# A change to a kernel

A Trainium2 kernel in raw Bass. Each change is traced through the code before it is run; then its result is given, and at the end why.

## The inputs

From the reference program:

~~~python
D_MODEL = 1024
BATCH = 1
SEQ = 1024
DEPTH = 2
DEC_BATCH = 1
DEC_SEQ = 1024
PAST_LEN = 128
N_GROUPS = 4
GROUP_W = D_MODEL // N_GROUPS
HEAD_DIM = 64
CONV_A_W = 3
MLA_HEADS = GROUP_W // HEAD_DIM
MLA_NOPE = 64
MLA_ROPE = 32
MLA_V = GROUP_W // MLA_HEADS
MLA_Q_RANK = 3 * D_MODEL // 16
MLA_KV_RANK = D_MODEL // 8
ROPE_THETA = 10000.0
CONV_C_W = 31
SWA_HEADS = GROUP_W // HEAD_DIM
SWA_KV_HEADS = 2
SWA_G = SWA_HEADS // SWA_KV_HEADS
WINDOW = 128
BLOCK = 128
N_BUCKETS = 32
MAX_DIST = 128
EPS = 1e-6
NEG = -1e30
IN_SIZES = (
    GROUP_W, GROUP_W, GROUP_W, GROUP_W,
    MLA_Q_RANK, MLA_KV_RANK, MLA_ROPE, GROUP_W,
    GROUP_W, GROUP_W, GROUP_W,
    SWA_HEADS * HEAD_DIM, SWA_KV_HEADS * HEAD_DIM,
    SWA_KV_HEADS * HEAD_DIM, GROUP_W,
)
IN_WIDTH = sum(IN_SIZES)
kernel_name = "hybrid_parallel_group_encoder"
_drawn_inputs = setup_inputs
def setup_inputs(seed: int = 0) -> dict:
    key = jax.random.key(seed)
    ks = jax.random.split(key, 20)
    f = jnp.float32
    nrm = lambda k, shape, sc: jax.random.normal(k, shape, f) * sc
    return {
        "x_prompt": jax.random.normal(ks[0], (BATCH, SEQ, D_MODEL), f),
        "x_sample": jax.random.normal(ks[1], (DEC_BATCH, DEC_SEQ, D_MODEL), f),
        "g_pre": 1.0 + nrm(ks[2], (DEPTH, D_MODEL), 0.01),
        "g_post": 1.0 + nrm(ks[3], (DEPTH, D_MODEL), 0.01),
        "w_in": nrm(ks[4], (DEPTH, D_MODEL, IN_WIDTH), D_MODEL ** -0.5),
        "w_out": nrm(ks[5], (DEPTH, N_GROUPS * GROUP_W, D_MODEL), (N_GROUPS * GROUP_W) ** -0.5),
        "conv_a_w": nrm(ks[6], (DEPTH, CONV_A_W, GROUP_W), CONV_A_W ** -0.5),
        "conv_a_b": nrm(ks[7], (DEPTH, GROUP_W), 0.01),
        "mla_g_q": 1.0 + nrm(ks[8], (DEPTH, MLA_Q_RANK), 0.01),
        "mla_w_q_up": nrm(ks[9], (DEPTH, MLA_Q_RANK, MLA_HEADS * (MLA_NOPE + MLA_ROPE)), MLA_Q_RANK ** -0.5),
        "mla_g_kv": 1.0 + nrm(ks[10], (DEPTH, MLA_KV_RANK), 0.01),
        "mla_w_kv_up": nrm(ks[11], (DEPTH, MLA_KV_RANK, MLA_HEADS * (MLA_NOPE + MLA_V)), MLA_KV_RANK ** -0.5),
        "conf_w_dw": nrm(ks[12], (DEPTH, CONV_C_W, GROUP_W), CONV_C_W ** -0.5),
        "conf_b_dw": nrm(ks[13], (DEPTH, GROUP_W), 0.01),
        "conf_ln_g": 1.0 + nrm(ks[14], (DEPTH, GROUP_W), 0.01),
        "conf_ln_b": nrm(ks[15], (DEPTH, GROUP_W), 0.01),
        "conf_w_pw": nrm(ks[16], (DEPTH, GROUP_W, GROUP_W), GROUP_W ** -0.5),
        "swa_sink": nrm(ks[17], (DEPTH, SWA_HEADS), 0.5),
        "rel_bias": nrm(ks[18], (N_BUCKETS, SWA_HEADS), 0.5),
    }
def setup_inputs(seed=0):
    import zlib
    import numpy as np
    out = dict(_drawn_inputs(seed))
    spreads = {}
    factors = {'g_post': 5.161,
     'conv_a_b': 5.527,
     'mla_g_q': 8.0,
     'mla_g_kv': 8.0,
     'conf_b_dw': 4.748,
     'conf_ln_g': 7.963,
     'conf_ln_b': 8.0,
     'swa_sink': 64.0}
    for name, (base, spread) in spreads.items():
        noise = np.random.default_rng([zlib.crc32(name.encode()), seed]).standard_normal(out[name].shape)
        drawn = base * np.exp(spread * noise) if base else spread * noise
        out[name] = __import__('jax').numpy.asarray(drawn.astype(out[name].dtype))
    for name, factor in factors.items():
        out[name] = (out[name] * factor).astype(out[name].dtype)
    return out
~~~

## The kernel

This version passes the check below. Parts that the changes do not touch are left out, as marked.

~~~python
import math
from contextlib import ExitStack
import numpy as np
import concourse.bass as bass
from concourse import mybir
F32 = mybir.dt.float32
F32R = mybir.dt.float32r
ACT = mybir.ActivationFunctionType
ALU = mybir.AluOpType
AX = mybir.AxisListType
P = 128
D = 1024
T = 1024
L = 2
S = 2
KD = D // P
NT = T // P
HALF = 512
GW = D // 4
HD = 64
HEADS = GW // HD
NOPE, ROPE = 64, 32
QR, KVR = 3 * D // 16, D // 8
TAPS_A, TAPS_C = 3, 31
PAD_C = (TAPS_C - 1) // 2
BUCKETS, WINDOW, MAX_DIST = 32, 128, 128
EPS = 1e-6
NEG = -1e30
EARLY = 4
B_SCALE = (NOPE + ROPE) ** -0.5
D_SCALE = HD ** -0.5
CHUNKS = ["dq0", "dq1", "dk", "dv", "dg0", "dg1",
# ... lines 33 to 35 left out
C = {name: n for n, name in enumerate(CHUNKS)}
NC = len(CHUNKS)
LATER = ["pw0", "pw1", "bcast_kv", "dv_t", "bv0", "bv1", "rope", "rope_sw",
# ... lines 39 to 41 left out
RAW = CHUNKS[:16] + ["w_pw"] + CHUNKS[16:] + ["w_q", "w_kv"] + [f"w_out{k}" for k in range(KD)]
POS = {name: n for n, name in enumerate(RAW)}
RAWS = 3
STATS = 3
XS = 4
XP = 2
TH = ["dg0", "dg1", "cvb0", "cvb1", "cg0", "cg1", "ag0", "ag1", "bg0", "cz0", "cz1", "bg1"]
TH = {name: n + 1 for n, name in enumerate(TH)}
CAT = {"ag0": 0, "ag1": 1, "bg0": 2, "bg1": 3, "cg0": 4, "cg1": 5, "dg0": 6, "dg1": 7}
P_AW, P_AB = 0, 2 * TAPS_A
P_CW = P_AB + 2
P_CB = P_CW + 2 * TAPS_C
P_LG, P_LB = P_CB + 2, P_CB + 4
P_GQ, P_GKV = P_CB + 6, P_CB + 8
P_SINK = P_GKV + 1
P_N = P_SINK + HEADS
NB = HEADS * NT
W_OUT_AT = {NB * 5 // 8 + 2 * k: k for k in range(EARLY)}
class Chain:
    def __init__(self, eng, sem):
        self.eng, self.sem, self.n = eng, sem, 0
    def add(self, ins):
        self.n += 1
        ins.then_inc(self.sem, 1)
        return self.n
    def wait(self, n=None):
        n = self.n if n is None else n
        if n > 0:
            self.eng.wait_ge(self.sem, n)
def build(nc, x, w_in, w_out, w_q, w_kv, w_pw, par, g_pre, g_post, rel_bias, onehot, band, rope, y):
    with ExitStack() as ctx:
        base = nc.sbuf_base
        top = [(base + 63) // 64 * 64]
        def region(kb):
            at = top[0]
            top[0] += int(kb * 1024)
            assert top[0] <= nc.sbuf_usable_end, (top[0], nc.sbuf_usable_end)
            return at
        def at(name, shape, dt, addr):
            return nc.alloc_sbuf_tensor_at(name, shape, dt, offset=addr)
        def sem(name):
            return ctx.enter_context(nc.semaphore(name))
# ... lines 84 to 94 left out
        r_pw = region(4)
# ... lines 96 to 98 left out
        K = 1024
# ... lines 100 to 105 left out
        Pd = at("Pd", [P, 2, 2, 384], F32, r_big + 40 * K)
# ... lines 107 to 127 left out
        UP = T + 2 * PAD_C + 2
# ... lines 129 to 142 left out
        small = [r_small]
        def sm(name, cols, dt=F32, rows=P):
            t = at(name, [rows, cols], dt, small[0])
            small[0] += (4 * cols + 31) // 32 * 32
            assert small[0] <= top[0]
            return t
        ident = sm("ident", P)
# ... lines 150 to 159 left out
        rsq = sm("rsq", NT)
        ngs = sm("ngs", HEADS)
        oss = sm("oss", NT)
        ors = sm("ors", NT)
        dmx = sm("dmx", 4)
        dnm = sm("dnm", 4)
        des = sm("des", 4)
        dsm = sm("dsm", 4)
        dex = sm("dex", 4)
        drc = sm("drc", 4)
        bmx = sm("bmx", NB)
        bnb = sm("bnb", NB)
        bsm = sm("bsm", NB)
        brc = sm("brc", NB)
        tmpD = at("tmpD", [P, 2, P], F32, r_pw)
        tmpB = at("tmpB", [P, 2, 256], F32, r_pw)
        rbB = at("rbB", [P, 2, 256], F32, r_pw + 2 * K)
        junk = at("junk", [P, D], F32, r_b + 8 * K)
        oh = at("oh", [BUCKETS, 512], F32, r_cat)
        rb = at("rb", [BUCKETS, HEADS], F32, r_cat + 2 * K)
        bandT = at("bandT", [HEADS, 512], F32, r_cat + 4 * K)
        bvec = at("bvec", [HEADS, 512], F32, r_cat + 6 * K)
        ps = ctx.enter_context(nc.psum_tensor("ps", [P, 8, 512], F32))
        vec_dram = nc.dram_tensor("bias_by_distance", (HEADS, P, 512), F32, kind="Internal")
        p_ld, p_st, p_rd, p_id, p_mm, p_bv = (sem(n) for n in ("p_ld", "p_st", "p_rd", "p_id", "p_mm", "p_bv"))
        with nc.Block() as block:
            @block.gpsimd
            def _(pool):
                pool.memset(ident[:, :], 0.0).then_inc(p_id, 1)
                pool.memset(ones[:, :], 1.0)
                pool.memset(expo[:, :], -0.5)
                pool.wait_ge(p_id, 1)
                pool.affine_select(out=ident[:, :], in_=ident[:, :], compare_op=ALU.not_equal, fill=1.0,
                                   base=0, pattern=[[-1, P]], channel_multiplier=1).then_inc(p_id, 1)
            @block.sync
            def _(sp):
# ... lines 196 to 199 left out
                sp.wait_ge(p_bv, 1)
                sp.dma_start(vec_dram.ap(), bvec[:, :].unsqueeze(1).broadcast_to([HEADS, P, 512])).then_inc(p_st, 16)
                sp.wait_ge(p_st, 16)
                sp.dma_start(bias[:, :, :], bass.AP(vec_dram, P - 1, [[511, P], [512 * P, HEADS], [1, 384]])
                             ).then_inc(p_rd, 16)
                for n in range(XP):
                    sp.dma_start(xp[:, n, :], x[0, n * P:(n + 1) * P, :]).then_inc(p_rd, 16)
                sp.dma_start(gpre[:, :], g_pre[0:1].broadcast_to([P, D])).then_inc(p_rd, 16)
                for i in range(RAWS):
                    sp.dma_start(raw[:, i, :], w_in[0, i]).then_inc(p_rd, 16)
# ... lines 210 to 212 left out
            def _(pe):
                pe.wait_ge(p_ld, 48)
                pe.matmul(ps[0:HEADS, 0, :], rb[:, :], oh[:, :], start=True, stop=True).then_inc(p_mm, 1)
            @block.vector
            def _(dve):
                dve.wait_ge(p_mm, 1)
                dve.tensor_tensor(bvec[:, :], ps[0:HEADS, 0, :], bandT[:, :], ALU.add).then_inc(p_bv, 1)
        names = ("next_ld gpost_ld sq_ok rs_ok xn_ok xt_ok hhi hlo whi wlo ch_done th_ok th_used "
                 "pads_ok own_dve own_act own_pool conv_own conv_ok st_cp mcol_ok xc_ok xsq_ok cvar_ok crs_ok y_ok "
                 "chi_ok clo_ok st_b bsq_ok bstat_ok brs_ok dst_hi dst_lo vd_hi vd_lo lat_hi lat_lo kr_ok "
                 "ke_hi ke_lo ko_ok zero_ok ds_mm ds_ok dm_ok de_ok dr_ok dp_ok dt_mm dpt_hi dpt_lo do_mm do_tmp do_ok "
                 "rbc_ok vb_hi vb_lo qr_ok qr_hi qr_lo kt_ok k_hi k_lo q_hi q_lo qrope_ok "
                 "bs_mm bm_ok be_ok br_ok bt_mm bpt_hi bpt_lo bo_mm bo_tmp bo_ok "
                 "chi2 clo2 o_mm osq_ok ovar_ok ors_ok o1_ok o2_ok "
                 "free0 free1").split()
        q = {n: sem(n) for n in names}
        x_ld = [sem(f"x_ld{i}") for i in range(XS)]
        y_st = [sem(f"y_st{i}") for i in range(XS)]
        w_ld = [sem(f"w_ld{i}") for i in range(RAWS)]
        per_pass = list(q.values()) + x_ld + y_st + w_ld
# ... lines 233 to 243 left out
        def x_tile(n):
            return xp[:, n, :] if n < XP else xs[:, (n - XP) % XS, :]
        def x_landed(n):
            return x_ld[(n - XP) % XS], 16 * ((n - XP) // XS + 1)
        def residual_landed(n):
            before = len([m for m in range(XP, NT) if (m - XP) % XS == n % XS])
            return x_ld[n % XS], 16 * (before + n // XS + 1)
        def free_at(name):
            s_, value = read_by[name]
            return q[s_], value
        def pair(c):
            return ps[:, 2 * (c % 2):2 * (c % 2) + 2, :].rearrange("p b n -> p (b n)")
        def chunk_ps(name):
            return pair(C[name])
        def keys(n):
            k0, k1 = max(0, n - 1), min(NT - 1, n + 1)
            return k0, k1 - k0 + 1, (k0 - n + 1) * P
        DU = [(n, kv) for n in range(NT) for kv in range(2)]
        CONV_STEPS = {C["cg0"] + i: t for i, t in enumerate(
            np.array_split(np.arange(TAPS_C), C["bq0"] - C["cg0"]))}
        with nc.Fori(0, L) as layer:
          with nc.Fori(0, S) as seq:
            with nc.Block() as block:
                @block.sync
                def _(sp):
                    lay = bass.ds(layer, 1)
                    sq_ = bass.ds(seq, 1)
                    def load_g(src, s_):
                        sp.dma_start(gvec[:, :], src[lay].broadcast_to([P, D])).then_inc(s_, 16)
                    def load_x(src, n, slot):
                        sp.dma_start(xs[:, slot, :], src[sq_, n * P:(n + 1) * P, :]
                                     .rearrange("o p d -> (o p) d")).then_inc(x_ld[slot], 16)
                    def load_norm(src):
                        for n in range(XP, NT):
                            if n >= XP + XS:
                                sp.wait_ge(q["xt_ok"], n - XS + 1)
                            load_x(src, n, (n - XP) % XS)
                    def prefetch(src, seq_, lay_):
                        for n in range(XP):
                            sp.dma_start(xp[:, n, :], src[seq_, n * P:(n + 1) * P, :].rearrange("o p d -> (o p) d")
                                         ).then_inc(q["next_ld"], 16)
                        sp.dma_start(gpre[:, :], g_pre[lay_].broadcast_to([P, D])).then_inc(q["next_ld"], 16)
                        for i in range(RAWS):
                            sp.dma_start(raw[:, i, :], w_in[lay_, i].rearrange("o p n -> (o p) n")
                                         ).then_inc(q["next_ld"], 16)
                        sp.dma_start(parT[:, :], par[lay_].rearrange("o p c -> (o p) c")).then_inc(q["next_ld"], 16)
# ... lines 290 to 313 left out
                    def residual(src):
                        for n in range(NT):
                            if n < XS:
                                sp.wait_ge(q["bs_mm"], NB)
                            else:
                                sp.wait_ge(y_st[n % XS], 16)
                            load_x(src, n, n % XS)
                            if n >= 1:
                                store(n - 1)
                    def store(n):
                        sp.wait_ge(q["o2_ok"], n + 1)
                        sp.dma_start(y[sq_, n * P:(n + 1) * P, :].rearrange("o p d -> (o p) d"),
                                     xs[:, n % XS, :]).then_inc(y_st[n % XS], 16)
# ... lines 327 to 343 left out
                def _(pe):
                    mm, tr = pe.matmul, pe.transpose
                    three = ((0, 0), (0, 1), (1, 0))
                    def x_transpose(n):
                        pe.wait_ge(q["xn_ok"], n + 1)
                        if n >= 2:
                            pe.wait_ge(q["hlo"], n - 1)
                        b = 4 + 2 * (n % 2)
                        for k in range(KD):
                            last = tr(ps[:, b + k // 4, k % 4 * P:(k % 4 + 1) * P],
                                      x_tile(n)[:, k * P:(k + 1) * P], ident[:, :])
                        last.then_inc(q["xt_ok"], 1)
                    def wait_pair(c):
                        if c >= 2:
                            pe.wait_ge(*free_at(by_number[c - 2]))
# ... lines 359 to 371 left out
                    def column_sums(bank, col, parts):
                        for n in range(NT):
                            for j, t in enumerate(parts):
                                last = mm(ps[:, bank, col + n:col + n + 1], t[:, n * P:(n + 1) * P],
                                          ones[0:t.shape[0], 0:1], start=(j == 0), stop=(j == len(parts) - 1))
                        return last
                    def spread(dst, src):
                        for n in range(NT):
                            last = tr(dst[:, n * P:(n + 1) * P], src[:, n:n + 1].broadcast_to([P, P]),
                                      ident[:, :])
                        return last
# ... lines 383 to 414 left out
                    for m in range(2):
# ... lines 416 to 425 left out
                        last.then_inc(q["ch_done"], 1)
                    pe.wait_ge(q["brs_ok"], 1)
                    wait_pair(C["bcast_kv"])
                    spread(chunk_ps("bcast_kv"), brs[:, NT:2 * NT]).then_inc(q["ch_done"], 1)
# ... lines 430 to 434 left out
                    def d_scores(u):
                        n, kv = DU[u]
                        k0, nk, _ = keys(n)
                        if u >= 2:
                            pe.wait_ge(q["ds_ok"], u - 1)
                        else:
                            pe.wait_ge(*free_at(("dv_t", "bcast_kv")[u]))
                        for g in range(2):
                            for part in range(2):
                                last = mm(ps[:, 2 * (u % 2) + g, 0:nk * P],
                                          Qst[:, 2 * kv + g, n * P:(n + 1) * P],
                                          Kst[:, kv, part, k0 * P:(k0 + nk) * P],
                                          start=(part == 0), stop=(part == 1))
                        last.then_inc(q["ds_mm"], 1)
                    def d_transpose(u):
                        n, kv = DU[u]
                        _, nk, _ = keys(n)
                        pe.wait_ge(q["dp_ok"], u + 1)
                        if u >= 1:
                            pe.wait_ge(q["dpt_lo"], u)
                        else:
                            pe.wait_ge(q["y_ok"], 2)
                        for b in range(nk):
                            for g in range(2):
                                last = tr(bank45[:, (2 * b + g) * P:(2 * b + g + 1) * P],
                                          Pd[:, u % 2, g, b * P:(b + 1) * P], ident[:, :])
                        last.then_inc(q["dt_mm"], 1)
                    def d_out(u):
                        n, kv = DU[u]
                        k0, nk, _ = keys(n)
                        pe.wait_ge(q["dpt_lo"], u + 1)
                        if u >= 2:
                            pe.wait_ge(q["do_ok"], u - 1)
                        for b in range(nk):
                            for part in range(2):
                                last = mm(ps[:, 6 + u % 2, 0:2 * P], Vd[:, k0 + b, kv, :, :],
                                          PTd[:, u % 2, part, b * 2 * P:(b + 1) * 2 * P],
                                          start=(b == 0 and part == 0), stop=(b == nk - 1 and part == 1))
                        last.then_inc(q["do_mm"], 1)
                    pe.wait_ge(q["dst_lo"], 8)
                    pe.wait_ge(q["vd_lo"], 1)
                    pe.wait_ge(q["bstat_ok"], 3)
                    NU = len(DU)
# ... lines 478 to 485 left out
                    for c, t0 in (("bv0", 0), ("bv1", NT // 2)):
                        pe.wait_ge(q["ds_ok"], NU)
                        wait_pair(C[c])
                        for i in range(NT // 2):
# ... lines 490 to 494 left out
                    def q_up(name, col):
                        c = C[name]
                        for kt, rows in ((0, P), (1, QR - P)):
                            for a, b in three:
                                for h in range(2):
                                    last = mm(ps[:, 2 * (c % 2) + h, :], wup[0:rows, a, kt, col:col + P],
                                              qlR[0:rows, kt, b, h * HALF:(h + 1) * HALF],
                                              start=(kt == 0 and (a, b) == (0, 0)),
                                              stop=(kt == 1 and (a, b) == (1, 0)))
                        last.then_inc(q["ch_done"], 1)
# ... lines 505 to 540 left out
                    def b_transpose(u):
                        pe.wait_ge(q["be_ok"], u + 1)
                        for half in range(2):
                            if u >= 1:
                                pe.wait_ge(q["bpt_lo"], 2 * u + half - 1)
                            else:
                                pe.wait_ge(q["dpt_lo"], NU)
                            for k in range(NT // 2):
                                col = half * HALF + k * P
                                last = tr(ps[:, 4 + half, k * P:(k + 1) * P], Pb[:, u % 2, col:col + P], ident[:, :])
                            last.then_inc(q["bt_mm"], 1)
# ... lines 552 to 596 left out
                def _(pool):
                    own = Chain(pool, q["own_pool"])
                    def rsqrt(dst, src, signal):
                        pool.tensor_tensor(dst, src, expo[:, 0:src.shape[1]], ALU.pow).then_inc(signal, 1)
                    for n in range(NT):
                        pool.wait_ge(q["sq_ok"], n + 1)
                        own.add(pool.tensor_scalar(ss[:, n:n + 1], ss[:, n:n + 1], 1.0 / D, EPS, ALU.mult, ALU.add))
                        own.wait()
                        rsqrt(rs[:, n:n + 1], ss[:, n:n + 1], q["rs_ok"])
                    pool.wait_ge(q["cvar_ok"], 1)
                    rsqrt(crs[:, :], cvar[:, :], q["crs_ok"])
                    pool.wait_ge(q["bstat_ok"], 3)
                    own.add(pool.tensor_tensor(brs[:, 0:NT], bvar[:, 0:NT], expo[:, :], ALU.pow))
                    rsqrt(brs[:, NT:2 * NT], bvar[:, 2 * NT:3 * NT], q["brs_ok"])
                    own.wait()
                    pool.tensor_scalar(rsq[:, :], brs[:, 0:NT], B_SCALE, None, ALU.mult).then_inc(q["brs_ok"], 1)
                    for u, (n, kv) in enumerate(DU):
                        _, nk, _ = keys(n)
                        pool.wait_ge(q["dr_ok"], u + 1)
                        pool.tensor_scalar(Pd[:, u % 2, 0, 0:nk * P], Pd[:, u % 2, 0, 0:nk * P],
                                           drc[:, 2 * (u % 2):2 * (u % 2) + 1], None, ALU.mult)
                        pool.tensor_scalar(Pd[:, u % 2, 1, 0:nk * P], Pd[:, u % 2, 1, 0:nk * P],
                                           drc[:, 2 * (u % 2) + 1:2 * (u % 2) + 2], None,
                                           ALU.mult).then_inc(q["dp_ok"], 1)
                    for n in range(NT):
                        pool.wait_ge(q["ovar_ok"], n + 1)
                        rsqrt(ors[:, n:n + 1], oss[:, n:n + 1], q["ors_ok"])
                @block.scalar
                def _(act):
                    own = Chain(act, q["own_act"])
                    bank45 = ps[:, 4:6, :].rearrange("p b n -> p (b n)")
                    def square_x(n):
                        if n >= XP:
                            act.wait_ge(*x_landed(n))
                        if n >= 1:
                            act.wait_ge(q["sq_ok"], n)
                        act.activation(junk[:, :], x_tile(n), ACT.Square,
                                       accum_out=ss[:, n:n + 1]).then_inc(q["sq_ok"], 1)
                    def h_hi(n):
                        act.wait_ge(q["xt_ok"], n + 1)
                        b = 4 + 2 * (n % 2)
                        act.activation(hT[:, 0, :, n * P:(n + 1) * P],
                                       ps[:, b:b + 2, :].rearrange("p b (k t) -> p (b k) t", t=P),
                                       ACT.Copy).then_inc(q["hhi"], 1)
                    def split_hi(name):
                        i = POS[name]
# ... lines 643 to 656 left out
                        else:
# ... lines 658 to 660 left out
                            dst = woR[int(name[5:])][:, 0, :]
                        act.activation(dst, src, ACT.Copy).then_inc(q["whi"], 1)
                    def tanh_half(name, src):
                        n = TH[name]
                        if n > 1:
                            act.wait_ge(q["th_used"], n - 1)
                        return act.activation(th[:, :], src, ACT.Tanh, scale=0.5).then_inc(q["th_ok"], 1)
# ... lines 668 to 688 left out
                    def b_square(j):
                        rows = (P, QR - P, P)[j]
                        act.wait_ge(*free_at(("bq0", "bq1", "bkv")[j]))
                        if j:
                            act.wait_ge(q["st_b"], j)
                        act.activation(aC[0:rows, :], rawB[0:rows, j, :], ACT.Square).then_inc(q["bsq_ok"], 1)
# ... lines 695 to 703 left out
                    for c, name in enumerate(CHUNKS):
# ... lines 705 to 717 left out
                        if name == "bg0":
# ... lines 719 to 721 left out
                            for j in range(2):
                                act.wait_ge(q["th_used"], TH[f"cz{j}"])
                                if j == 0:
                                    act.wait_ge(q["st_cp"], 3)
                                act.activation(cHi[:, j, :], accC[:, j, :], ACT.Copy).then_inc(q["chi_ok"], 1)
                    act.wait_ge(q["ch_done"], NC)
                    for j, rows, dst in ((0, P, qlR[:, 0, 0, :]), (1, QR - P, qlR[0:QR - P, 1, 0, :]), (2, P, kvR[:, 0, :])):
                        act.activation(dst, rawB[0:rows, j, :], ACT.Copy,
                                       scale=parT[0:rows, P_GQ + j:P_GQ + j + 1]).then_inc(q["lat_hi"], 1)
                    for h in range(HEADS):
                        r = HD * (h % 2)
                        act.activation(Qst[r:r + HD, h, :], rawD[r:r + HD, h // 2, :], ACT.Copy).then_inc(q["dst_hi"], 1)
                    for kv in range(2):
                        r = HD * kv
                        for r2 in range(0, P, HD):
                            act.activation(Kst[r2:r2 + HD, kv, 0, :], rawD[r:r + HD, 2, :], ACT.Copy).then_inc(q["dst_hi"], 1)
                    act.wait_ge(q["ch_done"], C["bcast_kv"] + 1)
                    act.activation(rbc[:, :], chunk_ps("bcast_kv"), ACT.Copy).then_inc(free_at("bcast_kv")[0], 1)
                    act.wait_ge(q["ch_done"], C["dv_t"] + 1)
                    act.activation(Vd[:, :, :, 0, :], chunk_ps("dv_t").rearrange("p (t v d) -> p t v d", t=NT, v=2),
                                   ACT.Copy).then_inc(q["vd_hi"], 1)
                    act.wait_ge(q["kr_ok"], 1)
                    act.wait_ge(q["dst_lo"], 8)
                    act.activation(Ke[HD:HD + ROPE, 0, :], rawB[HD:HD + ROPE, 1, :], ACT.Copy).then_inc(q["ke_hi"], 1)
                    act.wait_ge(q["ke_lo"], 1)
                    act.activation(Ko[ROPE:2 * ROPE, :, :], Ke[HD:HD + ROPE, :, :].bitcast(F32), ACT.Copy).then_inc(q["ko_ok"], 1)
                    act.wait_ge(q["lat_lo"], 3)
                    split_hi("w_q")
                    split_hi("w_kv")
                    def d_exp(u):
                        n, kv = DU[u]
                        _, nk, _ = keys(n)
                        s2 = 2 * (u % 2)
                        act.wait_ge(q["dm_ok"], u + 1)
                        for g in range(2):
                            act.activation(Pd[:, u % 2, g, 0:nk * P], Pd[:, u % 2, g, 0:nk * P], ACT.Exp,
                                           bias=dnm[:, s2 + g:s2 + g + 1], accum_out=dsm[:, s2 + g:s2 + g + 1])
                        act.activation(dex[:, s2:s2 + 2], des[:, s2:s2 + 2], ACT.Exp).then_inc(q["de_ok"], 1)
                    def d_hi(u):
                        n, kv = DU[u]
                        _, nk, _ = keys(n)
                        act.wait_ge(q["dt_mm"], u + 1)
                        if u >= 2:
                            act.wait_ge(q["do_mm"], u - 1)
                        act.activation(PTd[:, u % 2, 0, 0:nk * 2 * P], bank45[:, 0:nk * 2 * P], ACT.Copy).then_inc(q["dpt_hi"], 1)
                    def d_half(u):
                        act.wait_ge(q["do_mm"], u + 1)
                        if u == 0:
                            act.wait_ge(q["ch_done"], C["pw1"] + 1)
                        if u >= 2:
                            act.wait_ge(q["do_ok"], u - 1)
                        b = ps[:, 6 + u % 2, :]
                        act.activation(tmpD[0:HD, u % 2, :], b[HD:P, 0:P], ACT.Copy)
                        act.activation(tmpD[HD:P, u % 2, :], b[0:HD, P:2 * P], ACT.Copy).then_inc(q["do_tmp"], 1)
                    NU = len(DU)
                    for i in range(NU + 3):
                        if i < NU:
                            d_exp(i)
                        if 1 <= i <= NU:
                            d_hi(i - 1)
                        if 2 <= i <= NU + 1:
                            d_half(i - 2)
                    for n in range(NT):
                        name = ("bv0", "bv1")[2 * n // NT]
                        i = n % (NT // 2)
                        if i == 0:
                            act.wait_ge(q["ch_done"], C[name] + 1)
                        act.activation(Vb[:, n, :, 0, :], chunk_ps(name)[:, i * GW:(i + 1) * GW]
                                       .rearrange("p (h d) -> p h d", d=HD), ACT.Copy,
                                       scale=brs[:, NT + n:NT + n + 1]).then_inc(q["vb_hi"], 1)
                    act.wait_ge(q["qr_ok"], 1)
                    act.activation(qrR[:, 0, :], qrF[:, 0, :], ACT.Copy).then_inc(q["qr_hi"], 1)
                    def head_hi(p):
                        act.wait_ge(q["kt_ok"], p + 1)
                        act.activation(Ke[0:HD, 0, :], krt[0:HD, :], ACT.Copy).then_inc(q["k_hi"], 1)
                        act.activation(Ko[HD:P, 0, :], krt[HD:P, :], ACT.Copy).then_inc(q["k_hi"], 1)
                        name = f"bqn{p}"
                        act.wait_ge(q["ch_done"], C[name] + 1)
                        act.activation(Qe[0:HD, 0, :], chunk_ps(name)[0:HD, :], ACT.Copy).then_inc(q["q_hi"], 1)
                        act.activation(Qo[HD:P, 0, :], chunk_ps(name)[HD:P, :], ACT.Copy).then_inc(q["q_hi"], 1)
                    def b_exp(u):
                        act.wait_ge(q["bm_ok"], u + 1)
                        if u >= 2:
                            act.wait_ge(q["bt_mm"], 2 * u - 2)
                        elif u == 0:
                            act.wait_ge(q["qr_lo"], 1)
                        act.activation(Pb[:, u % 2, :], pair(u), ACT.Exp, bias=bnb[:, u:u + 1],
                                       scale=rsq[:, u % NT:u % NT + 1], accum_out=bsm[:, u:u + 1]).then_inc(q["be_ok"], 1)
                    def b_hi(u):
                        w = u // 2
                        if w >= 2:
                            act.wait_ge(q["bo_mm"], w - 1)
                        for half in range(2):
                            act.wait_ge(q["bt_mm"], 2 * u + half + 1)
                            act.activation(PTb[:, w % 2, 0, half * NT // 2:(half + 1) * NT // 2, u % 2 * P:(u % 2 + 1) * P],
                                           ps[:, 4 + half, :].rearrange("p (k t) -> p k t", t=P), ACT.Copy
                                           ).then_inc(q["bpt_hi"], 1)
                    def b_half(w):
                        h = 2 * w // NT
                        act.wait_ge(q["bo_mm"], w + 1)
                        if w >= 2:
                            act.wait_ge(q["bo_ok"], w - 1)
                        r, o = ((0, HD), (HD, 0))[h % 2]
                        b = ps[:, 6 + w % 2, :]
                        act.activation(tmpB[r:r + HD, w % 2, :], b[o:o + HD, 0:256], ACT.Copy)
                        act.activation(rbB[r:r + HD, w % 2, :], b[r:r + HD, 256:512], ACT.Copy).then_inc(q["bo_tmp"], 1)
                    def cat_hi(n):
                        if n >= 2:
                            act.wait_ge(q["o_mm"], n - 1)
                        act.activation(catR[:, n % 2, 0, :, :], cat[:, :, n * P:(n + 1) * P], ACT.Copy).then_inc(q["chi2"], 1)
                    head_hi(0)
                    for i in range(NB + 4):
# ... lines 834 to 859 left out
                def _(dve):
# ... lines 861 to 864 left out
                    def minus(dst, a, hi):
                        return tt(dst, a, hi.bitcast(F32), ALU.subtract)
                    def norm_x(n):
                        dve.wait_ge(q["rs_ok"], n + 1)
                        stt(x_tile(n), x_tile(n), rs[:, n:n + 1], gpre[:, :],
                            ALU.mult, ALU.mult).then_inc(q["xn_ok"], 1)
                    def h_lo(n):
                        dve.wait_ge(q["hhi"], n + 1)
                        b = 4 + 2 * (n % 2)
                        minus(hT[:, 1, :, n * P:(n + 1) * P],
                              ps[:, b:b + 2, :].rearrange("p b (k t) -> p (b k) t", t=P),
                              hT[:, 0, :, n * P:(n + 1) * P]).then_inc(q["hlo"], 1)
# ... lines 877 to 892 left out
                    def gate(name):
                        dve.wait_ge(q["th_ok"], TH[name])
                        stt(cat[:, CAT[name], :], th[:, :], 1.0, chunk_ps(name), ALU.add, ALU.mult
                            ).then_inc(q["th_used"], 1)
# ... lines 897 to 927 left out
                    def conv_taps(taps):
                        for t in taps:
                            for j in range(2):
                                w = parT[:, P_CW + TAPS_C * j + int(t):P_CW + TAPS_C * j + int(t) + 1]
                                if t == 0:
                                    conv.add(ts(accC[:, j, :], uC[:, j, 0:T], w, None, ALU.mult))
                                else:
                                    conv.wait(conv.n - 1)
                                    conv.add(stt(accC[:, j, :], uC[:, j, int(t):int(t) + T], w, accC[:, j, :],
                                                 ALU.mult, ALU.add))
# ... lines 938 to 1015 left out
                    own.add(tt(rawB[k_r, 1, :], rawB[k_r, 1, :], ropeT[k_r, 0, :], ALU.mult))
                    own.wait()
                    tt(rawB[k_r, 1, :], rawB[k_r, 1, :], krt[k_r, :], ALU.add).then_inc(q["kr_ok"], 1)
                    for h in range(HEADS):
                        r = HD * (h % 2)
# ... lines 1021 to 1023 left out
                    for kv in range(2):
                        r = HD * kv
                        for r2 in range(0, P, HD):
                            minus(Kst[r2:r2 + HD, kv, 1, :], rawD[r:r + HD, 2, :], Kst[r:r + HD, kv, 0, :]).then_inc(q["dst_lo"], 1)
                    dve.wait_ge(q["vd_hi"], 1)
                    minus(Vd[:, :, :, 1, :], chunk_ps("dv_t").rearrange("p (t v d) -> p t v d", t=NT, v=2),
                          Vd[:, :, :, 0, :]).then_inc(q["vd_lo"], 1)
                    dve.wait_ge(q["ke_hi"], 1)
                    minus(Ke[k_r, 1, :], rawB[k_r, 1, :], Ke[k_r, 0, :]).then_inc(q["ke_lo"], 1)
                    dve.memset(Ko[0:ROPE, :, :].bitcast(F32), 0.0).then_inc(q["zero_ok"], 1)
                    dve.memset(Qo[0:ROPE, :, :].bitcast(F32), 0.0).then_inc(q["zero_ok"], 1)
                    split_lo("w_q")
                    split_lo("w_kv")
                    def d_max(u):
                        n, kv = DU[u]
                        k0, nk, b0 = keys(n)
                        s2 = 2 * (u % 2)
                        dve.wait_ge(q["ds_mm"], u + 1)
                        if u >= 2:
                            dve.wait_ge(q["dt_mm"], u - 1)
                        stt(Pd[:, u % 2, :, 0:nk * P], ps[:, s2:s2 + 2, 0:nk * P], D_SCALE,
                            bias[:, 2 * kv:2 * kv + 2, b0:b0 + nk * P], ALU.mult, ALU.add).then_inc(q["ds_ok"], 1)
                        dve.wait_ge(q["ds_ok"], u + 1)
                        own.add(dve.tensor_reduce(dmx[:, s2:s2 + 2], Pd[:, u % 2, :, 0:nk * P], AX.X, ALU.max))
                        own.wait()
                        own.add(stt(dnm[:, s2:s2 + 2], dmx[:, s2:s2 + 2], -1.0, ngs[:, 2 * kv:2 * kv + 2], ALU.mult, ALU.min))
                        own.wait()
                        tt(des[:, s2:s2 + 2], dnm[:, s2:s2 + 2], parT[:, P_SINK + 2 * kv:P_SINK + 2 * kv + 2],
                           ALU.add).then_inc(q["dm_ok"], 1)
                    def d_recip(u):
                        s2 = 2 * (u % 2)
                        dve.wait_ge(q["de_ok"], u + 1)
                        own.add(tt(dsm[:, s2:s2 + 2], dsm[:, s2:s2 + 2], dex[:, s2:s2 + 2], ALU.add))
                        own.wait()
                        dve.reciprocal(drc[:, s2:s2 + 2], dsm[:, s2:s2 + 2]).then_inc(q["dr_ok"], 1)
                    def d_lo(u):
                        n, kv = DU[u]
                        _, nk, _ = keys(n)
                        dve.wait_ge(q["dpt_hi"], u + 1)
                        minus(PTd[:, u % 2, 1, 0:nk * 2 * P], bank45[:, 0:nk * 2 * P],
                              PTd[:, u % 2, 0, 0:nk * 2 * P]).then_inc(q["dpt_lo"], 1)
                    def d_combine(u):
                        n, kv = DU[u]
                        dve.wait_ge(q["do_tmp"], u + 1)
                        b, t = ps[:, 6 + u % 2, :], tmpD[:, u % 2, :]
                        own.add(tt(t[0:HD, :], b[0:HD, 0:P], t[0:HD, :], ALU.add))
                        own.add(tt(t[HD:P, :], b[HD:P, P:2 * P], t[HD:P, :], ALU.add))
                        own.wait()
                        y_ = cat[:, 6 + kv, n * P:(n + 1) * P]
                        stt(y_, t, 0.5, y_, ALU.mult, ALU.mult).then_inc(q["do_ok"], 1)
                    NU = len(DU)
                    for i in range(NU + 3):
                        if i < NU:
                            d_max(i)
                        if 1 <= i <= NU:
                            d_lo_u = i - 1
                        if i < NU:
                            d_recip(i)
                        if 1 <= i <= NU:
                            d_lo(d_lo_u)
                        if 2 <= i <= NU + 1:
                            d_combine(i - 2)
                    for n in range(NT):
                        name = ("bv0", "bv1")[2 * n // NT]
                        i = n % (NT // 2)
                        dve.wait_ge(q["vb_hi"], (n | 1) + 1)
                        stt(Vb[:, n, :, 1, :], chunk_ps(name)[:, i * GW:(i + 1) * GW].rearrange("p (h d) -> p h d", d=HD),
                                brs[:, NT + n:NT + n + 1], Vb[:, n, :, 0, :].bitcast(F32), ALU.mult, ALU.subtract
                                ).then_inc(q["vb_lo"], 1)
                    dve.wait_ge(q["ch_done"], C["rope"] + 1)
                    tt(qrF[:, 0, :], chunk_ps("rope"), ropeT[:, 0, :], ALU.mult).then_inc(free_at("rope")[0], 1)
                    dve.wait_ge(q["ch_done"], C["rope_sw"] + 1)
                    tt(qrF[:, 1, :], chunk_ps("rope_sw"), ropeT[:, 1, :], ALU.mult).then_inc(free_at("rope_sw")[0], 1)
                    dve.wait_ge(*free_at("rope"))
                    dve.wait_ge(*free_at("rope_sw"))
                    tt(qrF[:, 0, :], qrF[:, 0, :], qrF[:, 1, :], ALU.add).then_inc(q["qr_ok"], 1)
                    dve.wait_ge(q["qr_hi"], 1)
                    minus(qrR[:, 1, :], qrF[:, 0, :], qrR[:, 0, :]).then_inc(q["qr_lo"], 1)
                    dve.wait_ge(q["qr_lo"], 1)
                    def head_lo(p):
# ... lines 1104 to 1107 left out
                        else:
                            own.wait()
                            dve.wait_ge(q["kr_ok"], 1)
                            dve.wait_ge(*free_at("bcast_kv"))
                        tt(krt[:, :], chunk_ps(name), rbc[:, :], ALU.mult).then_inc(q["kt_ok"], 1)
                        for j, h in enumerate((2 * p, 2 * p + 1)):
                            Q, r = ((Qe, HD), (Qo, ROPE))[j]
# ... lines 1115 to 1122 left out
                    def b_max(u):
                        dve.wait_ge(q["bs_mm"], u + 1)
                        own.add(dve.tensor_reduce(bmx[:, u:u + 1], pair(u), AX.X, ALU.max))
                        own.wait()
                        ts(bnb[:, u:u + 1], bmx[:, u:u + 1], rsq[:, u % NT:u % NT + 1], -1.0,
                           ALU.mult, ALU.mult).then_inc(q["bm_ok"], 1)
                    def b_lo(u):
                        w = u // 2
                        for half in range(2):
                            dve.wait_ge(q["bpt_hi"], 2 * u + half + 1)
                            dst = PTb[:, w % 2, :, half * NT // 2:(half + 1) * NT // 2, u % 2 * P:(u % 2 + 1) * P]
                            minus(dst[:, 1], ps[:, 4 + half, :].rearrange("p (k t) -> p k t", t=P), dst[:, 0]
                                  ).then_inc(q["bpt_lo"], 1)
                    def b_recip(u):
                        dve.wait_ge(q["be_ok"], u + 1)
                        dve.reciprocal(brc[:, u:u + 1], bsm[:, u:u + 1]).then_inc(q["br_ok"], 1)
                    def b_combine(w):
                        h, i = divmod(2 * w, NT)
                        dve.wait_ge(q["bo_tmp"], w + 1)
                        r = HD * (h % 2)
                        rows = slice(r, r + HD)
                        b, t = ps[:, 6 + w % 2, :], tmpB[rows, w % 2, :]
                        own.add(tt(t, b[rows, 0:256], t, ALU.add))
                        own.wait()
                        own.add(tt(t, t, rbB[rows, w % 2, :], ALU.mult))
                        own.wait()
                        y_ = cat[rows, 2 + h // 2, i * P:(i + 2) * P]
                        stt(y_, t, 0.5, y_, ALU.mult, ALU.mult).then_inc(q["bo_ok"], 1)
                    def cat_lo(n):
                        dve.wait_ge(q["chi2"], n + 1)
                        minus(catR[:, n % 2, 1, :, :], cat[:, :, n * P:(n + 1) * P], catR[:, n % 2, 0, :, :]).then_inc(q["clo2"], 1)
# ... lines 1154 to 1186 left out
def _buckets(rel):
    half = BUCKETS // 2
    exact = half // 2
    n = np.abs(rel)
    large = exact + (np.log(np.maximum(n, 1) / exact) / math.log(MAX_DIST / exact) * (half - exact)).astype(np.int32)
    large = np.minimum(large, half - 1)
    return (rel > 0).astype(np.int32) * half + np.where(n < exact, n, large).astype(np.int32)
def _constants():
    dist = np.arange(512) - 255
    onehot = (np.arange(BUCKETS)[:, None] == _buckets(dist)[None, :]).astype(np.float32)
    band = np.broadcast_to(np.where(np.abs(dist) <= WINDOW, 0.0, NEG).astype(np.float32), (HEADS, 512))
    inv = np.float32(10000.0) ** (-np.arange(0, ROPE, 2, dtype=np.float32) / np.float32(ROPE))
    ang = np.arange(T, dtype=np.float32)[None, :] * inv[:, None]
    cos, sin = np.cos(ang), np.sin(ang)
    rope = np.stack([np.tile(np.concatenate([cos, cos]), (4, 1)), np.tile(np.concatenate([-sin, sin]), (4, 1))])
    return onehot, np.ascontiguousarray(band), rope.astype(np.float32)
# ... lines 1203 to 1215 left out
def _q_columns():
    h = np.arange(HEADS)[:, None] * (NOPE + ROPE)
    rot = NOPE + np.arange(ROPE)
    return np.concatenate([(h + np.arange(NOPE)).ravel(), (h + rot).ravel(), (h + np.roll(rot, -(ROPE // 2))).ravel()])
def _kv_columns():
    h = np.arange(HEADS)[:, None] * 2 * HD
    return np.concatenate([(h + np.arange(HD)).ravel(), (h + HD + np.arange(HD)).ravel()])
def kernel(x_prompt, x_sample, g_pre, g_post, w_in, w_out, conv_a_w, conv_a_b, mla_g_q, mla_w_q_up,
# ... lines 1224 to 1230 left out
    def blocks(a):
        return a.reshape(L, -1, 2, P).transpose(0, 3, 2, 1).reshape(L, P, -1)
# ... lines 1233 to 1254 left out
    ins = [nc.dram_tensor(n, a.shape, mybir.dt.from_np(a.dtype), kind="ExternalInput").ap() for n, a in arrays.items()]
    y = nc.dram_tensor("y", (S, T, D), F32, kind="ExternalOutput").ap()
# ... lines 1257 to 1260 left out
~~~

## The check

Each version is built for the chip and then run in the instruction-level simulator with its race detector on. The run must end, and the outputs must be finite and agree with the reference within bounds. A version can fail by a data race, a semaphore race, a deadlock, NaN or inf, wrong values, a read of memory that it has not written, or a refusal by the build. The simulator fills memory that was never written with NaN and refuses most reads of bytes that still belong to an earlier tile. The race detector takes semaphore waits and drains, with what follows from them, as order. Queue order serves between TensorE's matmuls and transposes, except in the row-tile case below; on another engine it does not order a compute instruction's write after an earlier compute instruction's read, whatever the distance. It also counts as data races, when nothing orders them, two engines on one PSUM bank and 32-partition quadrant, reads included; two matmuls from different row tiles of one tiling mode into one bank and quadrant; and two Pool instructions in which different Q7 cores both read or both write the same 16 partitions, the cores being counted from each operand's start partition. A wait on an engine's compute instruction covers its earlier compute instructions. Most reads of SBUF or PSUM bytes last written under another tensor's name are refused, padding included.

## Change 1, to the kernel above

~~~diff
--- before.py
+++ after.py
@@ -166,12 +166,13 @@
         des = sm("des", 4)
         dsm = sm("dsm", 4)
         dex = sm("dex", 4)
-        drc = sm("drc", 4)
+        drc = sm("drc", 4 * NT)
         bmx = sm("bmx", NB)
         bnb = sm("bnb", NB)
         bsm = sm("bsm", NB)
         brc = sm("brc", NB)
         tmpD = at("tmpD", [P, 2, P], F32, r_pw)
+        rbD = at("rbD", [P, 2, P], F32, r_pw + K)
         tmpB = at("tmpB", [P, 2, 256], F32, r_pw)
         rbB = at("rbB", [P, 2, 256], F32, r_pw + 2 * K)
         junk = at("junk", [P, D], F32, r_b + 8 * K)
@@ -220,7 +221,7 @@
         names = ("next_ld gpost_ld sq_ok rs_ok xn_ok xt_ok hhi hlo whi wlo ch_done th_ok th_used "
                  "pads_ok own_dve own_act own_pool conv_own conv_ok st_cp mcol_ok xc_ok xsq_ok cvar_ok crs_ok y_ok "
                  "chi_ok clo_ok st_b bsq_ok bstat_ok brs_ok dst_hi dst_lo vd_hi vd_lo lat_hi lat_lo kr_ok "
-                 "ke_hi ke_lo ko_ok zero_ok ds_mm ds_ok dm_ok de_ok dr_ok dp_ok dt_mm dpt_hi dpt_lo do_mm do_tmp do_ok "
+                 "ke_hi ke_lo ko_ok zero_ok ds_mm ds_ok dm_ok de_ok dr_ok dt_mm dpt_hi dpt_lo do_mm do_tmp do_ok "
                  "rbc_ok vb_hi vb_lo qr_ok qr_hi qr_lo kt_ok k_hi k_lo q_hi q_lo qrope_ok "
                  "bs_mm bm_ok be_ok br_ok bt_mm bpt_hi bpt_lo bo_mm bo_tmp bo_ok "
                  "chi2 clo2 o_mm osq_ok ovar_ok ors_ok o1_ok o2_ok "
@@ -449,7 +450,7 @@
                     def d_transpose(u):
                         n, kv = DU[u]
                         _, nk, _ = keys(n)
-                        pe.wait_ge(q["dp_ok"], u + 1)
+                        pe.wait_ge(q["de_ok"], u + 1)
                         if u >= 1:
                             pe.wait_ge(q["dpt_lo"], u)
                         else:
@@ -462,9 +463,13 @@
                     def d_out(u):
                         n, kv = DU[u]
                         k0, nk, _ = keys(n)
-                        pe.wait_ge(q["dpt_lo"], u + 1)
                         if u >= 2:
                             pe.wait_ge(q["do_ok"], u - 1)
+                        pe.wait_ge(q["dr_ok"], u + 1)
+                        for g in range(2):
+                            tr(ps[:, 6 + u % 2, (2 + g) * P:(3 + g) * P],
+                               drc[:, 2 * u + g:2 * u + g + 1].broadcast_to([P, P]), ident[:, :])
+                        pe.wait_ge(q["dpt_lo"], u + 1)
                         for b in range(nk):
                             for part in range(2):
                                 last = mm(ps[:, 6 + u % 2, 0:2 * P], Vd[:, k0 + b, kv, :, :],
@@ -610,14 +615,6 @@
                     rsqrt(brs[:, NT:2 * NT], bvar[:, 2 * NT:3 * NT], q["brs_ok"])
                     own.wait()
                     pool.tensor_scalar(rsq[:, :], brs[:, 0:NT], B_SCALE, None, ALU.mult).then_inc(q["brs_ok"], 1)
-                    for u, (n, kv) in enumerate(DU):
-                        _, nk, _ = keys(n)
-                        pool.wait_ge(q["dr_ok"], u + 1)
-                        pool.tensor_scalar(Pd[:, u % 2, 0, 0:nk * P], Pd[:, u % 2, 0, 0:nk * P],
-                                           drc[:, 2 * (u % 2):2 * (u % 2) + 1], None, ALU.mult)
-                        pool.tensor_scalar(Pd[:, u % 2, 1, 0:nk * P], Pd[:, u % 2, 1, 0:nk * P],
-                                           drc[:, 2 * (u % 2) + 1:2 * (u % 2) + 2], None,
-                                           ALU.mult).then_inc(q["dp_ok"], 1)
                     for n in range(NT):
                         pool.wait_ge(q["ovar_ok"], n + 1)
                         rsqrt(ors[:, n:n + 1], oss[:, n:n + 1], q["ors_ok"])
@@ -772,15 +769,18 @@
                             act.wait_ge(q["do_ok"], u - 1)
                         b = ps[:, 6 + u % 2, :]
                         act.activation(tmpD[0:HD, u % 2, :], b[HD:P, 0:P], ACT.Copy)
-                        act.activation(tmpD[HD:P, u % 2, :], b[0:HD, P:2 * P], ACT.Copy).then_inc(q["do_tmp"], 1)
+                        act.activation(tmpD[HD:P, u % 2, :], b[0:HD, P:2 * P], ACT.Copy)
+                        act.activation(rbD[0:HD, u % 2, :], b[0:HD, 2 * P:3 * P], ACT.Copy)
+                        act.activation(rbD[HD:P, u % 2, :], b[HD:P, 3 * P:4 * P], ACT.Copy).then_inc(q["do_tmp"], 1)
                     NU = len(DU)
                     for i in range(NU + 3):
+                        if 1 <= i <= NU:
+                            d_hi(i - 1)
                         if i < NU:
                             d_exp(i)
-                        if 1 <= i <= NU:
-                            d_hi(i - 1)
                         if 2 <= i <= NU + 1:
                             d_half(i - 2)
+                    act.wait_ge(q["brs_ok"], 2)
                     for n in range(NT):
                         name = ("bv0", "bv1")[2 * n // NT]
                         i = n % (NT // 2)
@@ -1055,7 +1055,7 @@
                         dve.wait_ge(q["de_ok"], u + 1)
                         own.add(tt(dsm[:, s2:s2 + 2], dsm[:, s2:s2 + 2], dex[:, s2:s2 + 2], ALU.add))
                         own.wait()
-                        dve.reciprocal(drc[:, s2:s2 + 2], dsm[:, s2:s2 + 2]).then_inc(q["dr_ok"], 1)
+                        dve.reciprocal(drc[:, 2 * u:2 * u + 2], dsm[:, s2:s2 + 2]).then_inc(q["dr_ok"], 1)
                     def d_lo(u):
                         n, kv = DU[u]
                         _, nk, _ = keys(n)
@@ -1069,6 +1069,8 @@
                         own.add(tt(t[0:HD, :], b[0:HD, 0:P], t[0:HD, :], ALU.add))
                         own.add(tt(t[HD:P, :], b[HD:P, P:2 * P], t[HD:P, :], ALU.add))
                         own.wait()
+                        own.add(tt(t, t, rbD[:, u % 2, :], ALU.mult))
+                        own.wait()
                         y_ = cat[:, 6 + kv, n * P:(n + 1) * P]
                         stt(y_, t, 0.5, y_, ALU.mult, ALU.mult).then_inc(q["do_ok"], 1)
                     NU = len(DU)
@@ -1076,13 +1078,11 @@
                         if i < NU:
                             d_max(i)
                         if 1 <= i <= NU:
-                            d_lo_u = i - 1
-                        if i < NU:
-                            d_recip(i)
-                        if 1 <= i <= NU:
-                            d_lo(d_lo_u)
+                            d_recip(i - 1)
+                            d_lo(i - 1)
                         if 2 <= i <= NU + 1:
                             d_combine(i - 2)
+                    dve.wait_ge(q["brs_ok"], 2)
                     for n in range(NT):
                         name = ("bv0", "bv1")[2 * n // NT]
                         i = n % (NT // 2)
~~~

### Trace

1. Hunks in order.
- `drc` goes from 4 to 4·NT = 32 columns.
- `rbD` is new, [P,2,P] F32 at `r_pw + K`.
- Semaphore `dp_ok` goes.
- `d_transpose` waits on `de_ok` instead.
- `d_out` gains a `dr_ok` wait and two transposes of `drc` into columns 256..511 of bank 6+u%2; its `dpt_lo` wait moves behind them.
- Pool's scaling of `Pd` goes.
- `d_half` copies those columns to `rbD`.
- ACT's loop runs `d_hi(i-1)` before `d_exp(i)`, and a `brs_ok` wait follows the loop.
- `d_recip` writes `drc[:, 2u:2u+2]`.
- `d_combine` multiplies by `rbD`.
- DVE's loop runs `d_recip(i-1)` and also gains a `brs_ok` wait.

2. `drc`: `DU` has 16 units, so the last write is columns 30 and 31, inside 32. `sm` grows by 112 bytes per partition, so no sum is needed. No column is reused within a pass, so DVE's write for u+2 cannot meet PE's read for u.

3. `rbD` placement. `tmpD` takes r_pw bytes 0..1023, `rbD` 1024..2047, `rbB` 2048..4095, in a 4 KiB region. Could it hit the pointwise weights while PE reads them? The first `d_half` waits `ch_done` for `pw1` before any copy, so those matmuls are over. `tmpB` slot 1 later covers the same bytes. ACT's `b_half` comes after its wait on `qr_ok`, which DVE raises after every `d_combine`; that covers the last read of `rbD`. `b_combine` reads `tmpB` rows that `b_half` has just written under that name.

4. `d_transpose` reading `Pd`. `de_ok` is raised by the `dex` activation, behind both `Exp` instructions on ACT, so a wait on it covers them. `d_max(2)` rewrites slot 0 after `dt_mm` 1, i.e. after transpose 0; `d_max(15)` waits `dt_mm` 14, transpose 13, same slot. The Pool accesses are gone, so nothing else touches `Pd`.

5. Banks 4 and 5 at u = 0: `dp_ok` used to bring order with DVE and ACT. Now `de_ok` 1 comes from `d_exp(0)`, which waited `dm_ok` 1 from DVE's `d_max(0)`; earlier work of both engines is covered, and Pool has no PSUM access. For u ≥ 1, `dpt_lo` u implies `d_hi(u-1)` and `d_lo(u-1)` are done.

6. The new transposes. For u = 0 and 1, is the early write into banks 6 and 7 ordered after their previous readers? The `dr_ok` wait stands in front. `d_recip(0)` waited `de_ok` 1, so earlier ACT and DVE instructions are both covered. For u = 2, `do_ok` 1 means `d_combine(0)`, which itself waited for `d_half(0)`'s last copy; u = 15 waits `do_ok` 14, unit 13 on the same bank. No reader shares the bank with these writes.

7. Does the following matmul spoil columns 256..511? `start=True` on the first matmul clears the bank's bits. The Trainium skill's PSUM page says only bits are cleared and unwritten bytes keep their data. The accumulation names only columns 0..255, and no transpose falls between its members, so no second clear breaks the group. PE order between the transpose and matmul is queue order, on full 128-row operands.

8. Meaning. `broadcast_to([P, P])` of a column, transposed, gives out[i,j] = drc[j] on all partitions, the same form as `spread`. Column 2u+g is head 2kv+g. `rbD[0:HD]` takes g=0 from 2P:3P and `rbD[HD:P]` takes g=1 from 3P:4P. In `PTd`, columns 0:P are g=0 and P:2P are g=1, and `tmpD` rows have the same split, so each row half meets its own reciprocal, indexed by query. The division is linear, so deferring it past the value matmul is exact algebra. Exponents are at most 0 because `dnm` is a min with `ngs`, and the denominator includes the sink, so neither overflow nor a zero sum appears.

9. `d_half` and `d_combine`. `do_mm` is on the last matmul and covers the transposes. `do_tmp` now sits on the fourth copy and covers the first three. ACT's refill for u+2 waits `do_ok` u+1, i.e. `d_combine(u)`, after the read of `rbD`. The new multiply follows `own.wait()`, and another wait precedes the `stt`; its two SBUF inputs both start at partition 0.

10. Two-slot statistics with the late `d_recip`. Can `d_exp(2)` overwrite `dsm` or `dex` slot 0 before `d_recip(0)` reads them? `d_exp(2)` waits `dm_ok` 3, raised in DVE trip 2; `d_recip(0)` was issued in trip 1, so that wait covers it. For u = 15, `d_recip(13)` is in trip 14 and `d_max(15)` in trip 15. `dnm` and `des` are rewritten by `d_max(u)` only after `d_recip(u-2)` waited `de_ok` u-1. Trip i = 16 runs `d_recip(15)`.

11. Deadlock. PE's loop over units is left out; the wait graph can still be followed. Scores(i) need `d_max(i-2)`. Transpose(i-1) needs `d_exp(i-1)` and `d_lo(i-2)`, both from trips up to i-1. ACT trip i starts with `d_hi(i-1)`, needing that transpose, not `d_exp(i)`. DVE's `d_max(i)` needs scores(i) and transpose(i-2). `d_recip(i-1)` needs `d_exp(i-1)`, already past. `d_lo(i-1)` needs `d_hi(i-1)`. `d_out(i-2)` needs `d_recip(i-2)` and `d_lo(i-2)`, from DVE trip i-1, and `d_combine(i-4)`. Trip 0: exp(0); trip 1: transpose(0), hi(0), recip(0), lo(0). Trip 17: out(15), half(15), combine(15). With PE trips of scores, transposes and outs in increasing units, no cycle forms.

12. What else hung on the removed Pool loop? `rsq` and `brs` are written by Pool; `dr_ok`/`dp_ok` had carried their completion to ACT and DVE. Their users on ACT and DVE are the `Vb` copies, `b_exp` and `b_max`. Both engines now wait `brs_ok` 2 before them, and the total per pass is exactly 2. Pool then goes straight to its `ovar_ok` waits; `ors` and `oss` keep their own semaphores. No printed line still names `dp_ok`.

13. Weighing. No step leaves a fault. The riskiest new access is the early transpose into banks 6 and 7 ahead of `dpt_lo`; `pe.wait_ge(q["dr_ok"], u + 1)` with the `do_ok` wait closes it. The next is the loss of Pool order on `rsq`, closed by the two `brs_ok` waits. What remains is the unseen PE trip order. The forecast is a pass.

Verdict before the run: it passes the check (chance of passing: 88 in 100).

### Result

The version passed the check.

## Why change 1 passed

A near version failed with a data race:

~~~text
RaceCondition: Single-core race (core 0)
READ(rsq_108) without proper synchronization with prior op WRITE(rsq_108) which is Pool instruction #30, but this READ is only synchronized with Pool instructions through #29.
Prior Instruction I-3997 :  PL TensorScalarPtr wait:S[own_pool]>=9 out=[dt.float32@rsq_108_set:[[8, 128], [1, 8]]] in=[dt.float32@brs_107_set:[[16, 128], [1, 8]], 0.10206207261596575] op0=AluOpType.mult reverse0=False op1=AluOpType.bypass reverse1=False apply_transpose=False is_tensor_scalar_addr=False is_scalar_tensor_tensor=False is_tensor_tensor_scan=False negate_second_output=False  update:S[brs_ok]++1
[cut]
~~~

From that version to this one:

~~~diff
--- before.py
+++ after.py
@@ -781,4 +781,5 @@
                         if 2 <= i <= NU + 1:
                             d_half(i - 2)
+                    act.wait_ge(q["brs_ok"], 2)
                     for n in range(NT):
                         name = ("bv0", "bv1")[2 * n // NT]
@@ -1082,4 +1083,5 @@
                         if 2 <= i <= NU + 1:
                             d_combine(i - 2)
+                    dve.wait_ge(q["brs_ok"], 2)
                     for n in range(NT):
                         name = ("bv0", "bv1")[2 * n // NT]
~~~

The easiest place to break was the end of the deleted Pool loop. It stood after `pool.tensor_scalar(rsq[:, :], brs[:, 0:NT], B_SCALE, ...)`, so in the earlier kernel `dp_ok` carried the `rsq` write to PE, and `dt_mm` carried it on to ACT and DVE. With the loop gone, the only printed order left is PE's `pe.wait_ge(q["brs_ok"], 1)` before `spread`, and `ch_done` after it. That covers the `rsqrt` which makes the first increment, not the `rsq` write which makes the second.

The near version's message says just this: the `rsq` write is Pool #30, with `update:S[brs_ok]++1`, and the read is ordered only through #29. The message is cut before the reader; it is likely DVE's `b_max(0)`, which reads `rsq` before raising `bm_ok`.

This version adds `wait_ge(q["brs_ok"], 2)` on both engines. The DVE wait stands ahead of `b_max`'s read of `rsq`. ACT's `b_exp` already waits for `bm_ok` from a later DVE instruction, so ACT's own wait looks redundant for `rsq` (not run). The rule, from the statement of the check and the message, is that a wait on an engine's compute instruction covers its earlier compute instructions, never a later one.

On a chip. No chip run of this version is shown, and a pass in the simulator leaves that open.

The trace in hindsight. The forecast was right, and step 12 decided it: it traced the lost Pool order on `rsq` and found both `brs_ok` waits.

Two details are false. Step 2's "grows by 112 bytes" should be 96: `sm` rounds to 32 bytes, so 16 bytes took 32 and now 128 are taken. Step 12's "`dr_ok`/`dp_ok` had carried their completion" is wrong for `dr_ok`, which DVE raises towards Pool; `dp_ok` did it, through PE and `dt_mm`.

Step 11 rested on the unprinted order of PE's unit loop, and step 8 on the unprinted computation of `ngs`. The pass settles for the checker the deadlock doubt, the early transposes into banks 6 and 7 and the values.

To carry over. To carry over: when a loop on one engine is deleted, list the earlier reads and writes of that engine whose completion its semaphore also carried, and check that each later access that conflicts with one of them, where no drain or barrier orders the two, still waits, itself or through another engine's wait, for the increment of that earlier instruction or of a later compute instruction of that engine, not only for an earlier increment of the same semaphore.
